# A change to a kernel

A Trainium2 kernel in Tile. Each change is traced through the code before it is run; then its result is given, and at the end why.

## The inputs

From the reference program:

~~~python
D_MODEL = 2048
BATCH = 1
SEQ = 512
DEPTH = 1
GRID_W = 64
MIX_WIDTH = D_MODEL
MLA_HEADS = 8
MLA_NOPE = 128
MLA_ROPE = 64
MLA_V = 128
MLA_Q_RANK = 512
MLA_KV_RANK = 256
ROPE_THETA = 10000.0
NA_HEADS = 8
NA_HEAD_DIM = 128
NA_ROWS_MAX = 8
NA_COLS = 16
D_FF = 4 * D_MODEL
Q_BLOCK = 128
NORM_EPS = 1e-6
MLA_WIDTH = MLA_HEADS * MLA_V
NA_WIDTH = NA_HEADS * NA_HEAD_DIM
MLA_QK = MLA_NOPE + MLA_ROPE
IN_COLS = MLA_Q_RANK + MLA_KV_RANK + MLA_ROPE + 3 * NA_WIDTH
kernel_name = "hybrid_mla_natten_sqrelu_block"
_drawn_inputs = setup_inputs
def setup_inputs(seed: int = 0) -> dict:
    key = jax.random.key(seed)
    ks = jax.random.split(key, 20)
    f32 = jnp.float32
    def nrm(k, shape, scale):
        return jax.random.normal(k, shape, f32) * scale
    def gain(k, n):
        return 1.0 + 0.02 * jax.random.normal(k, (DEPTH, n), f32)
    return {
        "x": jax.random.normal(ks[0], (BATCH, SEQ, D_MODEL), f32),
        "attn_norm_g": gain(ks[1], D_MODEL),
        "w_in": nrm(ks[2], (DEPTH, D_MODEL, IN_COLS), D_MODEL ** -0.5),
        "q_norm_g": gain(ks[3], MLA_Q_RANK),
        "w_uq": nrm(ks[4], (DEPTH, MLA_Q_RANK, MLA_HEADS * MLA_QK), MLA_Q_RANK ** -0.5),
        "kv_norm_g": gain(ks[5], MLA_KV_RANK),
        "w_ukv": nrm(ks[6], (DEPTH, MLA_KV_RANK, MLA_HEADS * (MLA_NOPE + MLA_V)), MLA_KV_RANK ** -0.5),
        "na_rpb": nrm(ks[7], (DEPTH, NA_HEADS, 2 * NA_ROWS_MAX - 1, 2 * NA_COLS - 1), 0.5),
        "mla_out_norm_g": gain(ks[8], MLA_WIDTH),
        "na_out_norm_g": gain(ks[9], NA_WIDTH),
        "w_out": nrm(ks[10], (DEPTH, MIX_WIDTH, D_MODEL), MIX_WIDTH ** -0.5),
        "mlp_norm_g": gain(ks[11], D_MODEL),
        "w_ff1": nrm(ks[12], (DEPTH, D_MODEL, D_FF), D_MODEL ** -0.5),
        "w_ff2": nrm(ks[13], (DEPTH, D_FF, D_MODEL), (1.5 * D_FF) ** -0.5),
        "final_norm_g": 1.0 + 0.02 * jax.random.normal(ks[14], (D_MODEL,), f32),
    }
def setup_inputs(seed=0):
    import zlib
    import numpy as np
    out = dict(_drawn_inputs(seed))
    spreads = {}
    factors = {'q_norm_g': 5.861,
     'kv_norm_g': 3.314,
     'mla_out_norm_g': 5.713,
     'na_out_norm_g': 5.424,
     'mlp_norm_g': 4.31,
     'final_norm_g': 2.8}
    for name, (base, spread) in spreads.items():
        noise = np.random.default_rng([zlib.crc32(name.encode()), seed]).standard_normal(out[name].shape)
        drawn = base * np.exp(spread * noise) if base else spread * noise
        out[name] = __import__('jax').numpy.asarray(drawn.astype(out[name].dtype))
    for name, factor in factors.items():
        out[name] = (out[name] * factor).astype(out[name].dtype)
    return out
~~~

## The kernel

This version passes the check below. Parts that the changes do not touch are left out, as marked.

~~~python
from contextlib import ExitStack
import numpy as np
import concourse.bass as bass
import concourse.tile as tile
from concourse import mybir
from concourse.masks import make_identity
from concourse._compat import with_exitstack
F32 = mybir.dt.float32
F32R = mybir.dt.float32r
AF = mybir.ActivationFunctionType
ALU = mybir.AluOpType
AX = mybir.AxisListType
PSUM = bass.MemoryType.PSUM
P = 128
D = 2048
S = 512
NM = S // P
DFF = 8192
QR, KVR, RP = 512, 256, 64
NCC = QR + KVR + RP
H = 8
# ... lines 22 to 24 left out
NA_SCALE = 128 ** -0.5
UNIT = 1024
CH = [512] + [1024] * 7 + [512]
NSP = 3
G_MLP, G_Q, G_KV, G_A, G_N, G_IN, G_END = 0, 16, 20, 22, 30, 38, 54
@with_exitstack
def block_kernel(ctx, tc, x, xT, w_c, w_ckv, w_qkv, w_uqn, w_uqr, w_ukv, rpb, gcols, w_out, w_ff1, w_ff2, w_ff2s, g_fin,
# ... lines 32 to 35 left out
    def open_pool(name, bufs=1, **kw):
        e = ExitStack()
        p = e.enter_context(tc.tile_pool(name=name, bufs=bufs, **kw))
        stacks[name] = e
        return p
    def close_pool(name):
        stacks.pop(name).close()
    const = open_pool("const", side="left")
    wp = open_pool("wp", side="left")
    ps_mm = open_pool("ps_mm", space=PSUM)
    ps_ax = open_pool("ps_ax", space=PSUM)
    def mmt(name):
        return ps_mm.tile([P, 512], F32, name=name, tag="mm", bufs=4)
    def sct(name):
        return ps_ax.tile([P, 512], F32, name=name, tag="sc", bufs=2)
    def trt(name):
        return ps_ax.tile([P, 512], F32, name=name, tag="tr", bufs=1)
    def pvt(name):
        return ps_ax.tile([P, 512], F32, name=name, tag="pv", bufs=1)
    def raw_unit(src, name):
        n = src.shape[-1]
        raw = wp.tile([P, UNIT], F32, name=name + "r", tag="raw", bufs=3)
        nc.sync.dma_start(out=raw[:, :n], in_=src)
        return raw[:, :n]
    def unit_bufs(name):
        return [wp.tile([P, UNIT], F32R, name=f"{name}{t}", tag=t, bufs=4) for t in ("hi", "lo")]
    def unit(src, k, name):
        raw = raw_unit(src, name)
        n = src.shape[-1]
        u = [t[:, :n] for t in unit_bufs(name)]
        split(u[0], u[1], raw)
        return [t.rearrange("p (k n) -> p k n", k=k) for t in u]
    def split(hi, lo, src, scale=None):
        if scale is None:
            nc.scalar.copy(hi, src)
            nc.vector.tensor_tensor(out=lo, in0=src, in1=hi.bitcast(F32), op=ALU.subtract)
        else:
            nc.scalar.activation(hi, src, AF.Copy, scale=scale)
            nc.vector.scalar_tensor_tensor(out=lo, in0=src, scalar=scale, in1=hi.bitcast(F32),
                                           op0=ALU.mult, op1=ALU.subtract)
    def mm3(ps, a, b, first, last):
        (ah, al), (bh, bl) = a, b
        nc.tensor.matmul(ps, ah, bh, start=first, stop=False)
        nc.tensor.matmul(ps, ah, bl, start=False, stop=False)
        nc.tensor.matmul(ps, al, bh, start=False, stop=last)
    def scaled_copy(i, dst, src, scale):
        if i % 2 == 0:
            nc.scalar.activation(dst, src, AF.Copy, scale=scale)
        else:
            nc.vector.tensor_scalar(out=dst, in0=src, scalar1=scale, scalar2=None, op0=ALU.mult)
    def pair(u, k, cs_):
        return tuple(t[:, k, cs_] for t in u)
    ident = const.tile([P, P], F32, name="ident")
    make_identity(nc, ident)
    nhalf = const.tile([P, 4], F32, name="nhalf")
    nc.gpsimd.memset(nhalf, -0.5)
    ones = const.tile([P, P], F32, name="ones")
    nc.gpsimd.memset(ones, 1.0)
    gc = const.tile([P, G_END], F32, name="gc")
    nc.scalar.dma_start(out=gc, in_=gcols)
    css = const.tile([P, 2, NM, RP // 2], F32, name="css")
    stat = const.tile([P, 96], F32, name="stat")
    def rstd(dst, ss, n, cnt):
        nc.vector.tensor_scalar(out=dst, in0=ss, scalar1=1.0 / n, scalar2=EPS, op0=ALU.mult, op1=ALU.add)
        nc.gpsimd.tensor_tensor(out=dst, in0=dst, in1=nhalf[:, :cnt], op=ALU.pow)
    HR = RP // 2
    KH = KD // 2
    SQ_, RQ_, SX, RX, SP, SS_ = 8, 12, 40, 4, 64, 68
    hpool = open_pool("hpool", side="right")
    AT = [[hpool.tile([P, 3, 256], F32R, name=f"AT{k}_{j}") for j in range(2)] for k in range(KH)]
    AS = [[hpool.tile([P, 4, 256], F32R, name=f"AS{k}_{j}") for j in range(2)] for k in range(KH)]
    lat = open_pool("lat", side="left")
    cn = lat.tile([P, NM, QR], F32, name="cn")
    ckn = lat.tile([P, NM, KVR + RP], F32, name="ckn")
# ... lines 110 to 140 stand in the diff
        TT(a12, a12, a11, ALU.subtract)
# ... lines 142 to 155 stand in the diff
        if pend is not None:
            sums(*pend)
# ... lines 158 to 171 stand in the diff
    sums(*pend)
    nc.scalar.dma_start(out=css, in_=cs)
# ... lines 174 to 188 stand in the diff
    g_d = tc.dram_tile([8, H, 47, 8], F32, name="g_d")
    b_d = tc.dram_tile([P, H, 256], F32, name="b_d")
    cq_d = tc.dram_tile([P, NM, QR], F32, name="cq_d")
    ckv_d = tc.dram_tile([P, NM, KVR], F32, name="ckv_d")
    kr_d = tc.dram_tile([P, NM, 2 * RP], F32, name="kr_d")
    q_d, k_d, v_d = ([tc.dram_tile([P, 1024], F32, name=f"{t}_d{p}") for p in range(4)] for t in "qkv")
    for qr in range(8):
        nc.gpsimd.dma_start(out=g_d[qr], in_=rpb[:, :, 7 - qr:15 - qr])
    for ql in range(16):
        nc.gpsimd.dma_start(out=b_d[ql * 8:(ql + 1) * 8],
                            in_=g_d[:, :, 15 - ql:47 - ql, :].rearrange("q h c r -> q h (c r)"))
    def opB(nm, src):
# ... lines 201 to 207 stand in the diff
                bh, bl = (t[:, kk] for t in bop)
                kw = dict(skip_group_check=True)
# ... lines 210 to 223 stand in the diff
        TT(v[0][:, :256], PY, m1, ALU.add)
        nc.scalar.copy(u2, PX)
        prod(PZ, "s1", opB(f"ot1{nm}", b11), True)
        nc.scalar.copy(z5, PZ)
        TT(b12, b22, b12, ALU.subtract)
        prod(PX, "s3", opB(f"ot3{nm}", b12), False)
        TT(v[1][:, 256:], PX, z5, ALU.add)
        prod(PZ, "s4", opB(f"ob22{nm}", b22), False)
        TT(v[1][:, :256], PZ, u2, ALU.add)
        TT(t2, b21, t2, ALU.subtract)
        prod(PX, "a22", opB(f"ot4{nm}", t2), False)
        return PX
# ... lines 236 to 242 stand in the diff
    def latents():
        for m in range(NM):
            nc.scalar.activation(jk, cn[:, m], AF.Square, accum_out=stat[:, SQ_ + m:SQ_ + m + 1])
        rstd(stat[:, RQ_:RQ_ + NM], stat[:, SQ_:SQ_ + NM], QR, NM)
        for m in range(NM):
            nc.scalar.activation(cn[:, m], cn[:, m], AF.Copy, scale=stat[:, RQ_ + m:RQ_ + m + 1])
        for m in range(NM):
            nc.scalar.activation(jk[:, :KVR], ckn[:, m, :KVR], AF.Square, accum_out=stat[:, 16 + m:17 + m])
        rstd(stat[:, 20:24], stat[:, 16:20], KVR, NM)
        for m in range(NM):
            c = ckn[:, m, :KVR]
            nc.scalar.activation(c, c, AF.Copy, scale=stat[:, 20 + m:21 + m])
        kt_ = jk.rearrange("p (j m r) -> p j m r", j=4, m=NM)
        x1, x2 = ckn[:, :, KVR:KVR + HR], ckn[:, :, KVR + HR:]
        for j, (a, f) in enumerate(((x1, css[:, 0]), (x2, css[:, 1]), (x1, css[:, 1]), (x2, css[:, 0]))):
            nc.vector.tensor_tensor(out=kt_[:, j], in0=a, in1=f, op=ALU.mult)
        nc.vector.tensor_tensor(out=krd[:, :, 0, :HR], in0=kt_[:, 0], in1=kt_[:, 1], op=ALU.subtract)
        nc.vector.tensor_tensor(out=krd[:, :, 0, HR:], in0=kt_[:, 2], in1=kt_[:, 3], op=ALU.add)
        nc.scalar.copy(krd[:, :, 1], krd[:, :, 0])
# ... lines 262 to 268 stand in the diff
        for nh in range(2):
            for kh in range(2):
                src = w_qkv[kh, 2 * i + nh]
                if nh == 0:
                    b.append(raw_unit(src, f"nb{kh}{nm}"))
                else:
                    t = nap.tile([P, UNIT], F32, name=f"nb{kh}1{nm}", tag="b1", bufs=2)
                    nc.sync.dma_start(out=t, in_=src)
                    b.append(t)
        def tile(t, w):
# ... lines 279 to 291 stand in the diff
            for g in range(2):
                t = sct(f"vt{p}_{g}").rearrange("p (m h d) -> p m h d", m=2, h=2)
                for mm in range(2):
                    m = 2 * g + mm
                    for h in range(2):
                        nc.tensor.transpose(t[:, mm, h], v[h][:, m * P:(m + 1) * P], ident)
                for mm in range(2):
                    m = 2 * g + mm
# ... lines 300 to 307 stand in the diff
    ssn = na.tile([P, S], F32, name="ssn")
    pbs = [na.tile([P, w], F32, name=f"pb{i}") for i, w in enumerate((256, 384, 384, 256))]
    nc.gpsimd.memset(pbs[0][:, 192:], 0.0)
    nc.gpsimd.memset(pbs[3][:, :64], 0.0)
    for i in (1, 2):
        nc.gpsimd.memset(pbs[i][:, :64], 0.0)
        nc.gpsimd.memset(pbs[i][:, 320:], 0.0)
    doff = (0, 64, 64, 64)
    k0s = (0, 64, 192, 320)
    nks = (192, 256, 256, 192)
    bvar = (0, 1, 1, 2)
# ... lines 319 to 325 stand in the diff
        nc.sync.dma_start(out=qT, in_=q_d[p][:, h2 * S:(h2 + 1) * S])
        nc.sync.dma_start(out=kT, in_=k_d[p][:, h2 * S:(h2 + 1) * S])
        nc.sync.dma_start(out=vn, in_=v_d[p].rearrange("p (m d) -> p m d", m=NM)[:, :, h2 * P:(h2 + 1) * P])
        bt = na.tile([P, 256], F32, name=f"bt{h}", tag="bt", bufs=1)
        nc.sync.dma_start(out=bt, in_=b_d[:, h, :])
# ... lines 331 to 360 stand in the diff
        nc.scalar.activation(og, po, AF.Copy, scale=gc[:, goff + h:goff + h + 1])
        if h == 0:
            nc.scalar.activation(ss, po, AF.Square)
        else:
            nc.scalar.activation(sq, po, AF.Square)
            nc.gpsimd.tensor_tensor(out=ss, in0=ss, in1=sq, op=ALU.add)
        nc.scalar.dma_start(out=dst[h * P:(h + 1) * P, :], in_=og)
    def token_rstd(ss, col, name):
        t = trt(name)
        for m in range(NM):
            nc.tensor.matmul(t[:, m:m + 1], ss[:, m * P:(m + 1) * P], ones[:, :1], start=True, stop=True)
# ... lines 372 to 385 stand in the diff
    qst = [qsp.tile([P, S], F32R, name=f"qst{h}") for h in range(H)]
    krh = qsp.tile([P, S], F32R, name="krh")
# ... lines 388 to 454 stand in the diff
        uq = unit(w_uqn[0, p], 4, f"wq{p}")
        return uq, unit(w_ukv[0, p], 2, f"wk{p}")
    def mla_qk(h, uq, u):
        h2 = h % 2
        pq = mmt(f"mq{h}")
        for k in range(4):
            mm3(pq, pair(uq, k, slice(h2 * P, (h2 + 1) * P)), tuple(c[:, k] for c in cq), k == 0, k == 3)
        qq = [att.tile([P, S], F32R, name=f"mqs{h}_{j}", tag=f"mq{j}", bufs=2) for j in range(2)]
        split(qq[0], qq[1], pq)
        pk = mmt(f"mk{h}")
        for k in range(2):
            mm3(pk, pair(u, k, slice(h2 * 256, h2 * 256 + 128)), tuple(c[:, k] for c in ckv), k == 0, k == 1)
        kk = [att.tile([P, S], F32R, name=f"mks{h}_{j}", tag=f"mk{j}", bufs=2) for j in range(2)]
        split(kk[0], kk[1], pk)
        return qq, kk
    def mla_v(p, u):
        v = [att.tile([P, NM, 256], F32R, name=f"mv{p}_{j}", tag=f"mv{j}", bufs=2) for j in range(2)]
        for m in range(NM):
            pv_ = mmt(f"mvp{p}_{m}")
            for k in range(2):
                mm3(pv_[:, :256].rearrange("p (h c) -> p h c", h=2), tuple(c[:, k, m * P:(m + 1) * P] for c in ckv),
                    tuple(t[:, k].rearrange("p (h c) -> p h c", h=2)[:, :, 128:] for t in u), k == 0, k == 1)
            split(v[0][:, m], v[1][:, m], pv_[:, :256])
        return v
    def mla_attn(p, h2, q, k, v):
        h = 2 * p + h2
        po = pvt(f"mo{h}")
        for half in range(2):
            pT = [att.tile([P, NM, 256], F32R, name=f"mpt{h}_{half}_{j}", tag=f"mpt{j}", bufs=2) for j in range(2)]
            for qh in range(2):
                i = 2 * half + qh
                isl = slice(i * P, (i + 1) * P)
                sp = sct(f"ms{h}_{i}")
                mm3(sp, tuple(t[:, isl] for t in q), k, True, False)
                nc.tensor.matmul(sp, qst[h][:, isl], krh, start=False, stop=False)
                nc.tensor.matmul(sp, qst[h][:RP, isl], krl, start=False, stop=True)
                st = att.tile([P, 4], F32, name=f"mst{h}_{i}", tag="mst", bufs=6)
                nc.vector.reduce_max(out=st[:, 0:1], in_=sp, axis=AX.X)
                nc.vector.tensor_scalar(out=st[:, 1:2], in0=st[:, 0:1], scalar1=-MLA_SCALE, scalar2=None, op0=ALU.mult)
                pb = att.tile([P, S], F32, name=f"mp{h}_{i}", tag="mp", bufs=3)
                nc.scalar.activation(pb, sp, AF.Exp, bias=st[:, 1:2], scale=MLA_SCALE, accum_out=st[:, 2:3])
                nc.vector.reciprocal(out=st[:, 3:4], in_=st[:, 2:3])
                nc.vector.tensor_scalar(out=pb, in0=pb, scalar1=st[:, 3:4], scalar2=None, op0=ALU.mult)
                t = trt(f"mt{h}_{i}")
                for b in range(NM):
                    nc.tensor.transpose(t[:, b * P:(b + 1) * P], pb[:, b * P:(b + 1) * P], ident)
                tv = t.rearrange("p (k n) -> p k n", k=NM)
                split(pT[0][:, :, qh * P:(qh + 1) * P], pT[1][:, :, qh * P:(qh + 1) * P], tv)
# ... lines 503 to 509 stand in the diff
        if h % 2 == 0:
            wts[p] = mla_weights(p)
        qks[h] = mla_qk(h, *wts[p])
# ... lines 513 to 520 stand in the diff
    def iot(name):
        return [iop.tile([P, UNIT], F32R, name=f"{name}_{j}", tag=f"io{j}", bufs=4) for j in range(2)]
    def load_T(src, i, name):
        t = [v.rearrange("p (k n) -> p k n", k=2) for v in iot(f"{name}{i}")]
        raw = wp.tile([P, UNIT], F32, name=f"{name}{i}r", tag="raw", bufs=3)
        rv = raw.rearrange("p (k n) -> p k n", k=2)
        nc.sync.dma_start(out=rv, in_=src.rearrange("(h p) n -> p h n", p=P)[:, 2 * i:2 * i + 2, :])
        split(t[0], t[1], rv)
        return t
    def out_half(aT, koff, n, evac, after=None, before=None):
        ps = [mmt(f"wo{koff}_{n}_{m}") for m in range(NM)]
        for g in range(4):
            u = unit(w_out[koff // 2 + g, n], 2, f"wo{koff}_{n}_{g}")
            for j in range(2):
                k = 2 * g + j
                for m in range(NM):
                    mm3(ps[m], tuple(t[:, j, m * P:(m + 1) * P] for t in aT[g]), pair(u, j, slice(0, 512)), k == 0, k == H - 1)
            if after is not None:
                after(g)
        if before is not None:
            before()
        for m in range(NM):
            evac(m, ps[m])
    aT = []
    X = []
    nT = [load_T(n_d, i, "nT") for i in range(4)]
    def load_X(n):
        for m in range(NM):
            nc.sync.dma_start(out=X[n][m], in_=x[m * P:(m + 1) * P, n * 512:(n + 1) * 512])
    def swap_pools():
        token_rstd(ssa, RA, "ra")
        close_pool("att")
        close_pool("qsp")
        xpool = open_pool("xpool", side="left")
        X.extend([xpool.tile([P, 512], F32, name=f"X{n}_{m}") for m in range(NM)] for n in range(4))
        load_X(0)
    for n in range(4):
        if n > 0:
            load_X(n)
        def ev(m, ps, n=n):
            xs = X[n][m]
            nc.vector.scalar_tensor_tensor(out=xs, in0=ps, scalar=stat[:, RN + m:RN + m + 1], in1=xs, op0=ALU.mult, op1=ALU.add)
        out_half(nT, 8, n, ev, (lambda g: aT.append(load_T(a_d, g, "aT"))) if n == 3 else None, swap_pools if n == 0 else None)
    ops1 = open_pool("ops1", side="right")
    hrp = open_pool("hrp", side="right")
    hr = hrp.tile([P, 8, S], F32, name="hr")
    hs_ = [hrp.tile([P, S], F32, name=f"hs{m}") for m in range(NM)]
    x_d = [tc.dram_tile([S, 512], F32, name=f"x_d{n}") for n in range(4)]
    ssx = const.tile([P, NM, 4], F32, name="ssx")
    ST = 48
    A = {k: [None, None] for k in ("a11", "a12", "a22", "s1", "s2", "s3", "s4")}
    def opt(pool, nm, g):
        if pool is iop:
            A[nm][g] = [v.rearrange("p (k n) -> p k n", k=4) for v in iot(f"{nm}_{g}")]
        else:
            A[nm][g] = [pool.tile([P, 4, 256], F32R, name=f"{nm}_{g}_{j}") for j in range(2)]
        return A[nm][g]
    def mix(n, t, pools, pool4):
        g = n % 2
        gks = [gc[:, G_MLP + 4 * n + j:G_MLP + 4 * n + j + 1] for j in range(4)]
# ... lines 581 to 608 left out
        def rest(pool):
# ... lines 610 to 613 left out
    for n in range(4):
        def ev(m, ps, n=n):
# ... lines 616 to 641 left out
        rest = mix(n, t, *((ops1, ops1) if n < 3 else (iop, rk)))
# ... lines 643 to 650 left out
    R2 = 32
    es = stat[:, ST + 8:ST + 8 + NM]
    nc.vector.reciprocal(out=es, in_=stat[:, ST:ST + NM])
# ... lines 654 to 656 left out
    nc.vector.reciprocal(out=stat[:, R2:R2 + NM], in_=stat[:, R2:R2 + NM])
# ... lines 658 to 673 left out
    def getA(a, kk):
        return tuple(t[:, kk % 4] for t in A[a][kk // 4])
    def ff1_pair(i):
# ... lines 677 to 679 left out
        t2 = sb(rk, "t2", i, UNIT, 1) if i else wp.tile([P, UNIT], F32, name="t2_0", tag="raw", bufs=3)
        PX = strassen_t(f"_{i}", getA, b, sb(rk, "m1", i, 256, 1), lambda t, w: sb(rk, t, i, w, 1), v, t2)
# ... lines 682 to 687 left out
        if strassen(c):
            a11, a21, a12, a22 = (vt[:, j * 256:(j + 1) * 256] for j in range(4))
            st = sb(vp, "sv", i, UNIT, 2)
            s1, s2, s3, s4 = (st[:, j * 256:(j + 1) * 256] for j in range(4))
# ... lines 692 to 707 left out
    F, SS = {}, {}
# ... lines 709 to 726 left out
        raw = fsp.tile([P, UNIT], F32, name=f"sr{c}_{q}", tag="fr", bufs=2)
# ... lines 728 to 731 left out
    def fk(c, k, m):
        nk = CH[c] // 256
# ... lines 734 to 742 left out
    def plain(c, n, k0, hook):
        ps = [f2t(f"f2_{c}_{n}_{m}") for m in range(NM)]
# ... lines 745 to 758 left out
    def sprod(ps, c, a, b, first):
        kw = dict(skip_group_check=True)
        src = (F if a[0] == "a" else SS)[c]
        for mm in range(2):
# ... lines 763 to 771 left out
    def spair(c, j, hook):
        nm = f"{c}_{j}"
        kg = 2 * (c - 1)
        def ld(kh, nh):
            src = w_ff2s[kg + kh, 2 * j + nh]
# ... lines 777 to 786 left out
        PX, PY, PZ = (half(f2t(f"s{x}{nm}")) for x in "xyz")
        t2 = fsp.tile([P, UNIT], F32, name=f"st2_{nm}", tag="st2", bufs=1)
# ... lines 789 to 811 left out
    k0 = 0
    for q in range(2):
        load_f(0, q)
    for c in range(NC_ - 1):
        nf = [(load_f, c + 1, q) for q in range(CH[c + 1] // 256)]
        ns_ = [(load_s, c + 1, q) for q in range(4)] if strassen(c + 1) else []
        def pop(lst):
            if lst:
                f, *a = lst.pop(0)
                f(*a)
# ... lines 822 to 838 left out
    for n in range(4):
        for g in range(2):
            src = w_ff2[k0 // 256 + g, n]
# ... lines 842 to 854 left out
    RF = 36
# ... lines 856 to 866 left out
    for m in range(NM):
        jk = lpool.tile([P, S], F32, name=f"fj{m}", tag="fj", bufs=1)
# ... lines 869 to 871 left out
        for n in range(4):
            ps = f2t(f"f2l_{m}_{n}")
            for k in range(4):
                mm3(ps, fk(NC_ - 1, k, m), pair(us[n, k // 2], k % 2, slice(0, 512)), k == 0, k == 3)
            xs = xf[n]
            nc.vector.scalar_tensor_tensor(out=xs, in0=ps, scalar=stat[:, R2 + m:R2 + m + 1], in1=xs, op0=ALU.mult, op1=ALU.add)
            nc.scalar.activation(jk, xs, AF.Square, accum_out=ssx[:, m, n:n + 1])
            if n < 3:
                TT(xs, xs, gF[:, n * 512:(n + 1) * 512], ALU.mult)
        r = stat[:, RF + m:RF + m + 1]
        nc.vector.reduce_sum(out=r, in_=ssx[:, m], axis=AX.X)
        rstd(r, r, D, 1)
        for n in (0, 3, 1, 2):
            sl = slice(n * 512, (n + 1) * 512)
            xs = xf[n]
            if n == 3:
                nc.vector.scalar_tensor_tensor(out=xs, in0=xs, scalar=r, in1=gF[:, sl], op0=ALU.mult, op1=ALU.mult)
# ... lines 889 to 891 left out
    for name in ("lpool", "fpool", "iop", "sfp", "ps_ax", "ps_mm", "wp", "const"):
        close_pool(name)
def _constants():
    t = np.arange(S)
    pos = ((t % 8) * 64 + t // 8).astype(np.float32)
    half = RP // 2
    inv = (np.float32(10000.0) ** (-np.arange(half, dtype=np.float32) / np.float32(half))).astype(np.float32)
    ang = (pos[:, None] * inv[None, :]).astype(np.float32)
    cs = np.stack([np.cos(ang), np.sin(ang)]).astype(np.float32)
    cs = np.ascontiguousarray(cs.reshape(2, NM, P, half).transpose(2, 0, 1, 3))
    mask = np.zeros((P, 3, 256), np.float32)
    ql = np.arange(P)[:, None] // 8
    j = np.arange(256)[None, :] // 8
    for v, (col, kcol) in enumerate(((ql, j - 8), (16 + ql, 8 + j), (48 + ql, 40 + j))):
        st = np.clip(col - 8, 0, 48)
        ok = (kcol >= st) & (kcol < st + 16)
        mask[:, v] = np.where(ok, 0.0, -1e30)
    return cs, mask
def kernel(**inputs):
    import concourse.bacc as bacc
    from concourse.bass_utils import run_bass_kernel_spmd
    a = {k: np.asarray(v) for k, v in inputs.items()}
# ... lines 914 to 916 left out
    rp = np.zeros((H, 47, 15), np.float32)
    rp[:, 8:39, :] = rpb.transpose(0, 2, 1)
    cs, mask = _constants()
    xp = a["x"].reshape(8, 64, D).transpose(1, 0, 2).reshape(S, D)
    gcols = np.concatenate([cols(a[n][0]) for n in ("mlp_norm_g", "q_norm_g", "kv_norm_g", "mla_out_norm_g", "na_out_norm_g", "attn_norm_g")], axis=1)
    def pack(w, k, n):
        kk, nn = w.shape
        return w.reshape(kk // (k * P), k, P, nn // n, n).transpose(0, 3, 2, 1, 4).reshape(kk // (k * P), nn // n, P, k * n)
    w2, r0 = [], 0
    for ch in CH:
        w2.append(a["w_ff2"][0][r0:r0 + ch].reshape(ch // 256, 2, P, D).transpose(1, 0, 2, 3).reshape(ch, D))
        r0 += ch
    w2 = np.concatenate(w2)
# ... lines 930 to 936 stand in the diff
        "w_uqn": pack(w_uq[:, :, :P].reshape(QR, H * P), 4, 256), "w_uqr": pack(w_uq[:, :, P:].reshape(QR, H * RP), 2, 512),
        "w_ukv": pack(a["w_ukv"][0], 2, 512),
        "rpb": rp, "gcols": gcols, "w_out": pack(a["w_out"][0], 2, 512), "w_ff1": pack(a["w_ff1"][0], 8, P),
        "w_ff2": pack(w2, 2, 512), "w_ff2s": pack(w2[512:DFF - 512, :NSP * 512], 4, 256), "g_fin": a["final_norm_g"], "cs": cs, "mask": mask,
    }
    nc = bacc.Bacc("TRN2", target_bir_lowering=False, num_devices=1)
    arrays, args = {}, []
    for name, v in feeds.items():
        v = np.ascontiguousarray(v)
        arrays[f"in_{name}_dram"] = v
        args.append(nc.dram_tensor(f"in_{name}_dram", v.shape, mybir.dt.from_np(v.dtype), kind="ExternalInput").ap())
    args.append(nc.dram_tensor("out_0_dram", (S, D), F32, kind="ExternalOutput").ap())
    with tile.TileContext(nc) as tc:
# ... lines 950 to 952 left out
    return np.ascontiguousarray(y.reshape(64, 8, D).transpose(1, 0, 2)).reshape(1, S, D)
~~~

## The check

Each version is built for the chip and then run in the instruction-level simulator with its race detector on. The run must end, and the outputs must be finite and agree with the reference within bounds. A version can fail by a data race, a semaphore race, a deadlock, NaN or inf, wrong values, a read of memory that it has not written, or a refusal by the build. The simulator fills memory that was never written with NaN and refuses most reads of bytes that still belong to an earlier tile. Tile gives a tile its slot at its first write; tiles of one tag take their slots in the order in which the code first writes them, while other ready work may be reordered; a deadlock over slots is found when the kernel is built. The race detector takes semaphore waits and drains, with what follows from them, as order. Queue order serves between TensorE's matmuls and transposes, except in the row-tile case below; on another engine it does not order a compute instruction's write after an earlier compute instruction's read, whatever the distance. It also counts as data races, when nothing orders them, two engines on one PSUM bank and 32-partition quadrant, reads included; two matmuls from different row tiles of one tiling mode into one bank and quadrant; and two Pool instructions in which different Q7 cores both read or both write the same 16 partitions, the cores being counted from each operand's start partition. A wait on an engine's compute instruction covers its earlier compute instructions. Most reads of SBUF or PSUM bytes last written under another tensor's name are refused, padding included.

## Change 1, to the kernel above

~~~diff
--- before.py
+++ after.py
@@ -110,31 +110,29 @@
     krd = lat.tile([P, NM, 2, RP], F32, name="krd")
     jk = lat.tile([P, QR], F32, name="jk")
     ln = open_pool("ln", side="left")
-    def square_sum(i, dst, src, junk):
-        nc.scalar.activation(junk, src, AF.Square, accum_out=dst)
-    def spread(name, col, ps):
-        for m in range(NM):
-            dg = ln.tile([P, P], F32, name=f"{name}{m}", tag="dg", bufs=2)
-            nc.vector.tensor_scalar(out=dg, in0=ident, scalar1=stat[:, col + m:col + m + 1], scalar2=None, op0=ALU.mult)
-            nc.tensor.matmul(ps[:, m * P:(m + 1) * P], ones, dg, start=True, stop=True)
-    xv = x.rearrange("(m p) n -> p m n", p=P)
-    xc = ln.tile([P, NM, 256], F32, name="xc", tag="xn", bufs=1)
-    nc.sync.dma_start(out=xc, in_=xv[:, :, :256])
-    rB = ln.tile([P, 4, 256], F32, name="rB")
-    for m in range(NM):
-        square_sum(m, stat[:, SP + m:SP + m + 1], xc[:, m], xc[:, m])
-    rstd(stat[:, SS_:SS_ + NM], stat[:, SP:SP + NM], 256, NM)
+    rB = ln.tile([P, S], F32, name="rB")
+    SO = (2, 3, 0, 1)
+    def load_xT(k):
+        t = ln.tile([P, 4, 256], F32, name=f"xt{k}", tag="xt", bufs=4)
+        for j in range(2 if k == 0 else 1):
+            w = 2 if k == 0 else 4
+            nc.sync.dma_start(out=t[:, j * w:(j + 1) * w], in_=xT[k].rearrange("p (b n) -> p b n", b=4)[:, j * w:(j + 1) * w])
+        return t
+    xt0 = load_xT(0)
+    ab = ln.tile([P, S], F32, name="ab")
+    x0 = xt0[:, :2].rearrange("p b n -> p (b n)")
+    nc.vector.scalar_tensor_tensor(out=ab, in0=x0, scalar=-1.0, in1=x0, op0=ALU.mult, op1=ALU.max)
     rt_ = mmt("rbt")
-    spread("dg", SS_, rt_)
-    rt2 = rt_.rearrange("p (h n) -> p h n", h=2)
-    nc.vector.tensor_copy(out=rB[:, 1:3], in_=rt2[:, 0:1].broadcast_to([P, 2, 256]))
-    nc.vector.tensor_copy(out=rB[:, 0:4:3], in_=rt2[:, 1:2].broadcast_to([P, 2, 256]))
+    nc.tensor.matmul(rt_, ones, ab, start=True, stop=True)
+    nc.vector.tensor_scalar(out=ab, in0=rt_, scalar1=1.0 / P, scalar2=1e-3, op0=ALU.mult, op1=ALU.add)
+    nc.vector.reciprocal(out=rB, in_=ab)
+    rB3 = rB.rearrange("p (b n) -> p b n", b=2)
     pcs = [mmt(f"pc{m}") for m in range(NM)]
     pks = [(sct, sct, trt, pvt)[m](f"pk{m}")[:, :KVR + RP] for m in range(NM)]
     def TT(out, a, b, op):
         nc.vector.tensor_tensor(out=out, in0=a, in1=b, op=op)
     def sums(k, xt):
-        a21, a11, a12, a22 = (xt[:, b] for b in range(4))
+        a21, a11, a22, a12 = (xt[:, b] for b in range(4))
         TT(a22, a21, a22, ALU.add)
         TT(a21, a11, a21, ALU.subtract)
         TT(a11, a22, a11, ALU.subtract)
@@ -142,14 +140,13 @@
         split(AS[k][0], AS[k][1], xt)
     pend = None
     for k in range(KH):
-        xt = ln.tile([P, 4, 256], F32, name=f"xt{k}", tag="xt", bufs=4)
-        nc.sync.dma_start(out=xt, in_=xT[k].rearrange("p (b n) -> p b n", b=4))
+        xt = load_xT(k) if k else xt0
         u = unit(w_c[k, 0], 2, f"wc{k}")
         u2 = unit(w_ckv[k, 0], 2, f"wk{k}")
         for j in range(2):
             nc.vector.scalar_tensor_tensor(out=xt[:, 2 * j:2 * j + 2], in0=xt[:, 2 * j:2 * j + 2],
                                            scalar=gc[:, G_IN + k + KH * j:G_IN + k + KH * j + 1],
-                                           in1=rB[:, 2 * j:2 * j + 2], op0=ALU.mult, op1=ALU.mult)
+                                           in1=rB3, op0=ALU.mult, op1=ALU.mult)
         a21 = [ln.tile([P, 256], F32R, name=f"a21_{k}_{j}", tag=f"a21{j}", bufs=2) for j in range(2)]
         split(AT[k][0], AT[k][1], xt[:, 1:4])
         split(a21[0], a21[1], xt[:, 0])
@@ -158,14 +155,14 @@
         pend = (k, xt)
         xn = ln.tile([P, 1024], F32, name=f"xn{k}", tag="xn", bufs=1)
         nc.sync.dma_start(out=xn, in_=x[(k // 2) * P:(k // 2 + 1) * P, (k % 2) * 1024:(k % 2 + 1) * 1024])
-        square_sum(k, stat[:, SX + k:SX + k + 1], xn, xn)
+        nc.scalar.activation(xn, xn, AF.Square, accum_out=stat[:, SX + k:SX + k + 1])
         for j in range(2):
             for m in range(NM):
                 ms = slice(m % 2 * P, (m % 2 + 1) * P)
                 if j == 0 and m > 1:
                     a = tuple(t[:, ms] for t in a21)
                 else:
-                    a = tuple(t[:, (m // 2 + 1 if j else 0), ms] for t in AT[k])
+                    a = tuple(t[:, (2 - m // 2 if j else 0), ms] for t in AT[k])
                 st, sp_ = k == 0 and j == 0, k == KH - 1 and j == 1
                 mm3(pcs[m], a, pair(u, j, slice(0, QR)), st, sp_)
                 mm3(pks[m], a, pair(u2, j, slice(0, KVR + RP)), st, sp_)
@@ -174,15 +171,21 @@
     nc.vector.reduce_sum(out=stat[:, RX:RX + NM], in_=stat[:, SX:SX + 2 * NM].rearrange("p (m j) -> p m j", j=2), axis=AX.X)
     r_ = stat[:, RX:RX + NM]
     nc.vector.tensor_scalar(out=r_, in0=r_, scalar1=1.0 / D, scalar2=EPS, op0=ALU.mult, op1=ALU.add)
+    nc.gpsimd.tensor_tensor(out=r_, in0=r_, in1=nhalf[:, :NM], op=ALU.pow)
+    rc = mmt("rc")
+    for m in range(NM):
+        nc.tensor.matmul(rc[:, m:m + 1], rB[:, SO[m] * P:(SO[m] + 1) * P], ident[:, :1], start=True, stop=True)
+    nc.vector.reciprocal(out=stat[:, SS_:SS_ + NM], in_=rc[:, :NM])
     TT(r_, r_, stat[:, SS_:SS_ + NM], ALU.mult)
-    TT(r_, r_, stat[:, SS_:SS_ + NM], ALU.mult)
-    nc.gpsimd.tensor_tensor(out=r_, in0=r_, in1=nhalf[:, :NM], op=ALU.pow)
     for m in range(NM):
         scaled_copy(m, cn[:, m], pcs[m], stat[:, RX + m:RX + m + 1])
     for m in range(NM):
         scaled_copy(m + 1, ckn[:, m], pks[m], stat[:, RX + m:RX + m + 1])
     rt_ = mmt("rhot")
-    spread("dh", RX, rt_)
+    for m in range(NM):
+        dg = ln.tile([P, P], F32, name=f"dg{m}", tag="dg", bufs=2)
+        nc.vector.tensor_scalar(out=dg, in0=ident, scalar1=stat[:, RX + m:RX + m + 1], scalar2=None, op0=ALU.mult)
+        nc.tensor.matmul(rt_[:, m * P:(m + 1) * P], ones, dg, start=True, stop=True)
     close_pool("ln")
     n_d = tc.dram_tile([P * H, S], F32, name="n_d")
     a_d = tc.dram_tile([P * H, S], F32, name="a_d")
@@ -201,7 +204,15 @@
         u = unit_bufs(nm)
         split(u[0], u[1], src)
         return [t.rearrange("p (k n) -> p k n", k=8) for t in u]
-    def strassen_t(nm, getA, b, m1, tile, v, t2, mid=None):
+    now, tasks = [0], []
+    def hook():
+        now[0] += 1
+        while tasks and tasks[0][0] <= now[0]:
+            tasks.pop(0)[2]()
+    def at(due, fn):
+        tasks.append((due, len(tasks), fn))
+        tasks.sort(key=lambda t: t[:2])
+    def strassen_t(nm, getA, b, m1, tile, v, t2):
         def prod(ps, a, bop, first):
             for kk in range(8):
                 ah, al = getA(a, kk)
@@ -210,14 +221,13 @@
                 nc.tensor.matmul(ps, bh, ah, start=first and kk == 0, stop=False, **kw)
                 nc.tensor.matmul(ps, bh, al, start=False, stop=False, **kw)
                 nc.tensor.matmul(ps, bl, ah, start=False, stop=kk == 7, **kw)
+            hook()
         b11, b21, b12, b22 = b
         PX, PY, PZ = mmt(f"px{nm}")[:, :256], mmt(f"py{nm}")[:, :256], mmt(f"pz{nm}")[:, :256]
         prod(PX, "a11", opB(f"ob11{nm}", b11), True)
         u2, z5 = tile("u2", 256), tile("z5", 256)
         nc.scalar.copy(m1, PX)
         prod(PY, "a12", opB(f"ob21{nm}", b21), True)
-        if mid is not None:
-            mid()
         TT(b11, b12, b11, ALU.subtract)
         TT(t2, b22, b11, ALU.subtract)
         prod(PX, "s2", opB(f"ot2{nm}", t2), False)
@@ -236,7 +246,7 @@
     nap = open_pool("nap", side="right")
     rho = nap.tile([P, S], F32, name="rho")
     nc.vector.tensor_copy(out=rho, in_=rt_)
-    HA = {"a11": (0, AT), "a12": (1, AT), "a22": (2, AT), "s3": (0, AS), "s2": (1, AS), "s4": (2, AS), "s1": (3, AS)}
+    HA = {"a11": (0, AT), "a12": (2, AT), "a22": (1, AT), "s3": (0, AS), "s2": (1, AS), "s4": (3, AS), "s1": (2, AS)}
     def getH(a, kk):
         b, t = HA[a]
         return tuple(w[:, b] for w in t[kk])
@@ -262,7 +272,7 @@
         nc.sync.dma_start(out=cq_d, in_=cn)
         nc.sync.dma_start(out=ckv_d, in_=ckn[:, :, :KVR])
         nc.sync.dma_start(out=kr_d, in_=krd.rearrange("p m d r -> p m (d r)"))
-    def na_proj(which, p, mid):
+    def na_proj(which, p):
         i = which * 4 + p
         nm = f"_{which}{p}"
         b = []
@@ -279,13 +289,13 @@
             return nap.tile([P, w], F32, name=f"n{t}{nm}", tag=t, bufs=1)
         vt = nap.tile([P, 1024], F32, name=f"nv{nm}", tag="v", bufs=2)
         v = [vt[:, h * 512:(h + 1) * 512] for h in range(2)]
-        PX = strassen_t(nm, getH, b, tile("m1", 256), tile, v, tile("t2", UNIT), mid)
+        PX = strassen_t(nm, getH, b, tile("m1", 256), tile, v, tile("t2", UNIT))
         if which < 2:
             nc.scalar.copy(v[0][:, 256:], PX)
             vv = vt.rearrange("p (h n) -> p h n", h=2)
             TT(vv, vv, rho.unsqueeze(1).broadcast_to([P, 2, S]), ALU.mult)
             nc.scalar.dma_start(out=(q_d, k_d)[which][p], in_=vt)
-            return None
+            return
         nc.scalar.copy(v[0][:, 256:], PX)
         def rest():
             vn = nap.tile([P, NM, 256], F32, name=f"vn{p}", tag="v", bufs=2)
@@ -300,8 +310,8 @@
                     nc.scalar.activation(vn[:, m].rearrange("p (h d) -> p h d", h=2), t[:, mm], AF.Copy,
                                          scale=stat[:, RX + m:RX + m + 1])
             nc.scalar.dma_start(out=v_d[p], in_=vn.rearrange("p m d -> p (m d)"))
-        return rest
-    vT = [na_proj(2, 0, None)]
+        at(now[0] + 2, rest)
+    na_proj(2, 0)
     latents()
     close_pool("lat")
     na = open_pool("na", side="left")
@@ -319,7 +329,7 @@
     boff = (64, 0, 0, 0)
     blk0 = (0, 0, 1, 2)
     nblk = (2, 3, 3, 2)
-    def na_attn(h):
+    def na_load(h):
         p, h2 = h // 2, h % 2
         qT, kT = (na.tile([P, S], F32, name=f"n{t}{h}", tag=f"n{t}", bufs=1) for t in "qk")
         vn = na.tile([P, NM, P], F32, name=f"nvn{h}", tag="nv", bufs=1)
@@ -331,30 +341,46 @@
         bm = na.tile([P, 3, 256], F32, name=f"bm{h}", tag="bm", bufs=1)
         nc.sync.dma_start(out=bm, in_=mask)
         nc.gpsimd.tensor_tensor(out=bm, in0=bm, in1=bt.unsqueeze(1).broadcast_to([P, 3, 256]), op=ALU.add)
-        po = pvt(f"no{h}")
+        return h, qT, kT, vn, bm
+    def na_steps(h, t0, gap):
+        d = {}
+        def start():
+            d["in"] = na_load(h)
+        at(t0 - 3, start)
         for i in range(4):
-            nk, k0 = nks[i], k0s[i]
-            sp = sct(f"ns{h}_{i}")
-            nc.tensor.matmul(sp[:, :nk], qT[:, i * P:(i + 1) * P], kT[:, k0:k0 + nk], start=True, stop=True)
-            pb = pbs[i]
-            pd = pb[:, doff[i]:doff[i] + nk]
-            nc.vector.scalar_tensor_tensor(out=pd, in0=sp[:, :nk], scalar=NA_SCALE,
-                                           in1=bm[:, bvar[i], boff[i]:boff[i] + nk], op0=ALU.mult, op1=ALU.add)
-            st = na.tile([P, 3], F32, name=f"nst{h}_{i}", tag="nst", bufs=4)
-            nc.vector.tensor_reduce(out=st[:, 0:1], in_=pd, axis=AX.X, op=ALU.max, negate=True)
-            nc.scalar.activation(pd, pd, AF.Exp, bias=st[:, 0:1], scale=1.0, accum_out=st[:, 1:2])
-            nc.vector.reciprocal(out=st[:, 2:3], in_=st[:, 1:2])
-            nc.vector.tensor_scalar(out=pd, in0=pd, scalar1=st[:, 2:3], scalar2=None, op0=ALU.mult)
-            tp = trt(f"nt{h}_{i}")
-            nb = nblk[i]
-            for b in range(nb):
-                nc.tensor.transpose(tp[:, b * P:(b + 1) * P], pb[:, b * P:(b + 1) * P], ident)
-            pT = na.tile([P, 384], F32, name=f"npt{h}_{i}", tag="npt", bufs=2)
-            nc.scalar.copy(pT[:, :nb * P], tp[:, :nb * P])
-            for b in range(nb):
-                nc.tensor.matmul(po[:, i * P:(i + 1) * P], vn[:, blk0[i] + b],
-                                 pT[:, b * P:(b + 1) * P], start=(b == 0), stop=(b == nb - 1))
-        finish_head(na, po, h, G_N, ssn, n_d, "n", 1)
+            t = t0 + int(i * gap)
+            def s1(i=i):
+                _, qT, kT, vn, bm = d["in"]
+                nk, k0 = nks[i], k0s[i]
+                sp = sct(f"ns{h}_{i}")
+                nc.tensor.matmul(sp[:, :nk], qT[:, i * P:(i + 1) * P], kT[:, k0:k0 + nk], start=True, stop=True)
+                pd = pbs[i][:, doff[i]:doff[i] + nk]
+                nc.vector.scalar_tensor_tensor(out=pd, in0=sp[:, :nk], scalar=NA_SCALE,
+                                               in1=bm[:, bvar[i], boff[i]:boff[i] + nk], op0=ALU.mult, op1=ALU.add)
+                st = na.tile([P, 3], F32, name=f"nst{h}_{i}", tag="nst", bufs=4)
+                nc.vector.tensor_reduce(out=st[:, 0:1], in_=pd, axis=AX.X, op=ALU.max, negate=True)
+                nc.scalar.activation(pd, pd, AF.Exp, bias=st[:, 0:1], scale=1.0, accum_out=st[:, 1:2])
+                nc.vector.reciprocal(out=st[:, 2:3], in_=st[:, 1:2])
+                nc.vector.tensor_scalar(out=pd, in0=pd, scalar1=st[:, 2:3], scalar2=None, op0=ALU.mult)
+            def s2(i=i):
+                tp = trt(f"nt{h}_{i}")
+                nb = nblk[i]
+                for b in range(nb):
+                    nc.tensor.transpose(tp[:, b * P:(b + 1) * P], pbs[i][:, b * P:(b + 1) * P], ident)
+                d[i] = na.tile([P, 384], F32, name=f"npt{h}_{i}", tag="npt", bufs=2)
+                nc.scalar.copy(d[i][:, :nb * P], tp[:, :nb * P])
+            def s3(i=i):
+                if i == 0:
+                    d["po"] = pvt(f"no{h}")
+                po, nb, vn = d["po"], nblk[i], d["in"][3]
+                for b in range(nb):
+                    nc.tensor.matmul(po[:, i * P:(i + 1) * P], vn[:, blk0[i] + b],
+                                     d[i][:, b * P:(b + 1) * P], start=(b == 0), stop=(b == nb - 1))
+                if i == 3:
+                    finish_head(na, po, h, G_N, ssn, n_d, "n", 1)
+            at(t, s1)
+            at(t + 2, s2)
+            at(t + 3, s3)
     def finish_head(pool, po, h, goff, ss, dst, tag, bufs=2):
         sq = pool.tile([P, S], F32, name=f"{tag}sq{h}", tag="fsq", bufs=1)
         og = pool.tile([P, S], F32, name=f"{tag}og{h}", tag="fog", bufs=bufs)
@@ -372,14 +398,12 @@
         nc.vector.tensor_scalar(out=stat[:, col:col + NM], in0=t[:, :NM], scalar1=1.0 / (H * P), scalar2=EPS, op0=ALU.mult, op1=ALU.add)
         nc.gpsimd.tensor_tensor(out=stat[:, col:col + NM], in0=stat[:, col:col + NM], in1=nhalf[:, :NM], op=ALU.pow)
     RN, RA, R2, RF = 24, 28, 32, 36
-    mid = vT[0]
     for p in range(4):
         for which in (2, 0, 1):
             if (p, which) != (0, 2):
-                mid = na_proj(which, p, mid)
-        if p > 0:
-            for h2 in range(2):
-                na_attn(2 * p - 2 + h2)
+                na_proj(which, p)
+        for h2 in range(2):
+            na_steps(2 * p + h2, now[0] + 4 + 8 * h2, 2)
     close_pool("nap")
     close_pool("hpool")
     qsp = open_pool("qsp", side="right")
@@ -388,67 +412,63 @@
     krl = qsp.tile([RP, S], F32R, name="krl")
     cq = [qsp.tile([P, 4, S], F32R, name=f"cq{j}") for j in range(2)]
     ckv = [qsp.tile([P, 2, S], F32R, name=f"ckv{j}") for j in range(2)]
-    ln = open_pool("ln", side="right")
+    ln = open_pool("ln", side="left")
     cn = ln.tile([P, NM, QR], F32, name="cnl")
     ckn = ln.tile([P, NM, KVR], F32, name="cknl")
     krs = ln.tile([P, NM, 2 * RP], F32, name="krs")
     nc.sync.dma_start(out=cn, in_=cq_d)
     nc.sync.dma_start(out=ckn, in_=ckv_d)
     nc.sync.dma_start(out=krs, in_=kr_d)
+    hook()
+    hook()
     for k in range(4):
-        t = (trt, pvt)[k % 2](f"ct{k}")
+        t = sct(f"ct{k}")
         for m in range(NM):
             nc.tensor.transpose(t[:, m * P:(m + 1) * P], cn[:, m, k * P:(k + 1) * P], ident)
         split(cq[0][:, k], cq[1][:, k], t, gc[:, G_Q + k:G_Q + k + 1])
+    hook()
+    for k in range(2):
+        t = sct(f"kt{k}")
+        for m in range(NM):
+            nc.tensor.transpose(t[:, m * P:(m + 1) * P], ckn[:, m, k * P:(k + 1) * P], ident)
+        split(ckv[0][:, k], ckv[1][:, k], t, gc[:, G_KV + k:G_KV + k + 1])
+    hook()
+    t = sct("krt")
+    for m in range(NM):
+        nc.tensor.transpose(t[:, m * P:(m + 1) * P], krs[:, m], ident)
+    nc.scalar.copy(krh, t)
+    nc.vector.tensor_tensor(out=krl, in0=t[:RP], in1=krh[:RP].bitcast(F32), op=ALU.subtract)
     urs = []
     for g in range(2):
         raw = raw_unit(w_uqr[g, 0], f"wr{g}")
         hi, lo = unit_bufs(f"wr{g}")
         split(hi, lo, raw)
         urs.append((hi, lo))
-    pr = []
+    qrn = ln.tile([P, NM, H, 2, 2, HR], F32, name="qrn")
     for m in range(NM):
-        pt = (mmt, sct)[m % 2](f"pr{m}")
+        pt = mmt(f"pr{m}")
         for k in range(4):
             mm3(pt, tuple(c[:, k, m * P:(m + 1) * P] for c in cq),
                 tuple(t[:, (k % 2) * 512:(k % 2 + 1) * 512] for t in urs[k // 2]), k == 0, k == 3)
-        pr.append(pt)
-    for k in range(2):
-        t = (trt, pvt)[k](f"kt{k}")
-        for m in range(NM):
-            nc.tensor.transpose(t[:, m * P:(m + 1) * P], ckn[:, m, k * P:(k + 1) * P], ident)
-        split(ckv[0][:, k], ckv[1][:, k], t, gc[:, G_KV + k:G_KV + k + 1])
-    t = trt("krt")
-    for m in range(NM):
-        nc.tensor.transpose(t[:, m * P:(m + 1) * P], krs[:, m], ident)
-    nc.scalar.copy(krh, t)
-    nc.vector.tensor_tensor(out=krl, in0=t[:RP], in1=krh[:RP].bitcast(F32), op=ALU.subtract)
-    qrn = ln.tile([P, NM, H, 2, 2, HR], F32, name="qrn")
-    for m in range(NM):
-        pv_ = pr[m].rearrange("p (h d r) -> p h d r", h=H, d=2)
+        hook()
+        pv_ = pt.rearrange("p (h d r) -> p h d r", h=H, d=2)
         cb = css[:, 0, m].unsqueeze(1).broadcast_to([P, H, HR])
         sb_ = css[:, 1, m].unsqueeze(1).broadcast_to([P, H, HR])
-        tt = [ln.tile([P, H, HR], F32, name=f"rt{m}_{j}", tag=f"rt{j}", bufs=1) for j in range(4)]
-        for j, (d, f) in enumerate(((0, cb), (1, sb_), (0, sb_), (1, cb))):
-            nc.vector.tensor_tensor(out=tt[j], in0=pv_[:, :, d], in1=f, op=ALU.mult)
-        nc.vector.tensor_tensor(out=qrn[:, m, :, 0, 0], in0=tt[0], in1=tt[1], op=ALU.subtract)
-        nc.vector.tensor_tensor(out=qrn[:, m, :, 0, 1], in0=tt[2], in1=tt[3], op=ALU.add)
+        for d, (f0, f1, op) in enumerate(((cb, sb_, ALU.subtract), (sb_, cb, ALU.add))):
+            o = qrn[:, m, :, 0, d]
+            tmp = ln.tile([P, H, HR], F32, name=f"rt{m}_{d}", tag="rt", bufs=2)
+            nc.vector.tensor_tensor(out=o, in0=pv_[:, :, 0], in1=f0, op=ALU.mult)
+            nc.vector.tensor_tensor(out=tmp, in0=pv_[:, :, 1], in1=f1, op=ALU.mult)
+            nc.vector.tensor_tensor(out=o, in0=o, in1=tmp, op=op)
         nc.scalar.copy(qrn[:, m, :, 1], qrn[:, m, :, 0])
-    def rope_T():
-        for h in range(H):
-            t = (pvt, trt)[h % 2](f"qt{h}")
-            for m in range(NM):
-                nc.tensor.transpose(t[:, m * P:(m + 1) * P],
-                                    qrn[:, m, h].rearrange("p e d r -> p (e d r)"), ident)
-            nc.scalar.copy(qst[h], t)
-            lo = qst[h][RP:]
-            nc.vector.tensor_tensor(out=lo, in0=t[RP:], in1=lo.bitcast(F32), op=ALU.subtract)
-    na_attn(6)
-    rope_T()
-    close_pool("ln")
-    na_attn(7)
-    token_rstd(ssn, RN, "rn")
-    close_pool("na")
+    def rope_T(h):
+        t = sct(f"qt{h}")
+        for m in range(NM):
+            nc.tensor.transpose(t[:, m * P:(m + 1) * P], qrn[:, m, h].rearrange("p e d r -> p (e d r)"), ident)
+        nc.scalar.copy(qst[h], t)
+        lo = qst[h][RP:]
+        nc.vector.tensor_tensor(out=lo, in0=t[RP:], in1=lo.bitcast(F32), op=ALU.subtract)
+    RN, RA, R2, RF = 24, 28, 32, 36
     att = open_pool("att", side="right")
     ssa = att.tile([P, S], F32, name="ssa")
     def mla_weights(p):
@@ -503,7 +523,7 @@
             for b in range(NM):
                 mm3(po[:, half * 256:(half + 1) * 256], tuple(t[:, b, h2 * P:(h2 + 1) * P] for t in v),
                     tuple(t[:, b] for t in pT), b == 0, b == NM - 1)
-        finish_head(att, po, h, G_A, ssa, a_d, "a")
+        finish_head(att, po, h, G_A, ssa, a_d, "a", 1)
     wts, vs, qks = {}, {}, {}
     def mla_proj(h):
         p = h // 2
@@ -513,8 +533,19 @@
         if h % 2 == 0:
             vs[p] = mla_v(p, wts[p][1])
     mla_proj(0)
+    hook()
+    mla_proj(1)
+    hook()
     for h in range(H):
-        if h + 1 < H:
+        rope_T(h)
+        hook()
+    close_pool("ln")
+    while tasks:
+        hook()
+    token_rstd(ssn, RN, "rn")
+    close_pool("na")
+    for h in range(H):
+        if 0 < h < H - 1:
             mla_proj(h + 1)
         mla_attn(h // 2, h % 2, *qks[h], vs[h // 2])
     iop = open_pool("iop", side="left")
@@ -930,7 +961,7 @@
     w_in, w_uq = a["w_in"][0], a["w_uq"][0].reshape(QR, H, QK)
     kperm = np.arange(D).reshape(2, D // 256, P).transpose(1, 0, 2).reshape(-1)
     xh = xp.T.reshape(2, D // 256, P, S)
-    xh = np.concatenate([xh[0][:, :, S // 2:], xh[0][:, :, :S // 2], xh[1]], axis=2)
+    xh = np.concatenate([xh[0][:, :, S // 2:], xh[0][:, :, :S // 2], xh[1][:, :, S // 2:], xh[1][:, :, :S // 2]], axis=2)
     feeds = {
         "x": xp, "xT": xh,
         "w_c": pack(w_in[kperm, :QR], 2, QR), "w_ckv": pack(w_in[kperm, QR:NCC], 2, KVR + RP), "w_qkv": pack(w_in[:, NCC:], 8, P),
~~~

### Trace

1. Diff in order.
 - `ln` start: the per-token scale becomes `rB` [128,512], from `mean|x|` of the first feature block. Tags `xn`, `dg` change, `xt` (4) is now first written by `xt0`. PSUM tag `mm` still serves `rbt`.
 - `sums`: blocks 2 and 3 swap names; `AT`, `AS` and `HA` indices and `xh` on the host follow.
 - `k` loop: `load_xT(k) if k else xt0`, `in1=rB3`, plain activation for the sum of squares, `2 - m // 2` index.
 - After the loop: `pow` moves before the products, a new PSUM tile `rc = mmt("rc")`, four one-column matmuls, a reciprocal into `stat[:, SS_:]`, one multiply instead of two.
 - `strassen_t`: `hook()` after each product, `mid` removed; `at`, `tasks`.
 - `na_proj`, `na_load`, `na_steps`: neighbourhood attention is cut into tasks; tags `nq`, `nk`, `nv`, `bm`, `npt`, PSUM `sc`, `tr`, `pv`.
 - Latent reload: `ln` now on the left, transposes in `sct`, tag `rt` (2), `rope_T(h)`.
 - MLA: `fog` bufs 1, `mla_proj(0)` and `(1)` early, a drain of `tasks`, pool closings.
 - Host: `xh` concatenation.

2. Host layout. `xh` becomes [half 0, tokens 256-511], [half 0, tokens 0-255], [half 1, tokens 256-511], [half 1, tokens 0-255], so the row stays 4*256 = 1024. `a21, a11, a22, a12` matches. For j=0 the scale multiplies blocks 0 and 1, for j=1 blocks 2 and 3, each in token order (second half, first half), which is the order of `rB3`. This closes.

3. Does each lhs choose the right block? `AT[k]` holds `xt[:, 1:4]`, so index 0 is a11, 1 is a22, 2 is a12. For j=1, m=0,1 give `2 - 0 = 2`, a12, tokens 0-255; m=2,3 give 1, a22, tokens 256-511. `HA` has a12 at 2 and a22 at 1. In `AS`, slot 2 now holds the former slot 3 combination: `TT(a22, a21, a22)` is in block 2 and `"s1": (2, AS)`; block 3 holds the result of `TT(a12, a12, a11, ALU.subtract)` and `"s4": (3, AS)`. The swap is consistent.

4. The scale. `ab` is max(-x, x), `ones` has K=128, M=128, `ab` has N=512, one bank of 2 KiB. `rt_` holds the sum over 128 features on every partition. `rB = 1/(sum/128 + 1e-3)` is positive and finite. The split load writes blocks 0-1 before `x0` is read, and blocks 2-3 before the j=1 scaling. `ab` is rewritten after the matmul reads it, with the data dependency through `rt_` as order. VectorE takes one PSUM input there, which is legal.

5. Arithmetic of the correction. Old: ((ms+eps)*ss^2)^-0.5 = rstd/ss. New: (ms+eps)^-0.5 times 1/rB. `rc[:, m]` is `rB[:, SO[m]*P...].T @ ident[:, :1]`, which is row 0 of `rB` for that token block. For m=0, SO[0]=2, columns 256-383 of `rB`, tokens 0-127; for m=3, SO[3]=1, columns 128-255, tokens 384-511. The values are right if `rc` can be computed.

6. Can `rc` obtain a slot? The tag is
 `return ps_mm.tile([P, 512], F32, name=name, tag="mm", bufs=4)`.
 First writes under `mm` in code order: `rbt` takes slot 0; `pc0`, `pc1`, `pc2` take slots 1, 2, 3; `pc3` waits for `rbt`. The last reader of `rbt` is `nc.vector.tensor_scalar(out=ab, in0=rt_, ...)`, independent of any `pc`, so slot 0 is freed and `pc3` takes it. NM = 512 // 128 = 4, so `pc0` to `pc3` now hold all four slots. `pks` draw from `sc`, `sc`, `tr`, `pv`, which are other tags, and give no room to `mm`.

7. Loop trips. At k=0, j=0 `st` is true and the accumulations start. At k=4 they continue. At k=7, j=1 `sp_` is true and they end. No `pc` is read inside the loop, so none is released there. Their only readers are
 `scaled_copy(m, cn[:, m], pcs[m], stat[:, RX + m:RX + m + 1])`.
 The sixth tile of the tag is `rc`, first written by
 `nc.tensor.matmul(rc[:, m:m + 1], ...)`, and this write stands before those copies. It needs one of the four `pc` tiles to be released.

8. Could the copy of `pc0` run ahead of `rc`, since other ready work may be reordered? The copy reads `stat[:, RX + m]` as its scale. That column was last written by `TT(r_, r_, stat[:, SS_:SS_ + NM], ALU.mult)` with `r_ = stat[:, RX:RX + NM]`. The TT reads `stat[:, SS_:SS_ + NM]`, written by `nc.vector.reciprocal(out=stat[:, SS_:SS_ + NM], in_=rc[:, :NM])`, which reads `rc`. The chain is:
 - matmul into `rc` waits for release of a `pc` tile;
 - that release waits for its `scaled_copy`;
 - the copy waits for the TT;
 - the TT waits for the reciprocal;
 - the reciprocal waits for the matmul into `rc`.
 Every link is a true read-after-write or the slot rule. No reordering breaks it.

9. Could the old form have had the same cycle, making this count wrong? In the old code `spread("dg", SS_, rt_)` filled `rbt` before the `pc` tiles were written, and `SS_` came from `rstd` in SBUF. After the loop the next `mm` tile was `rhot`, first written after the copies of `pcs`, which could run. Only `pc0` to `pc3` were live when the scale was formed. The new `rc` is a fifth simultaneous holder. The count therefore agrees with the passing code and exceeds four only with the change.

10. Could a spare bank help? `mm` 4, `sc` 2, `tr` 1, `pv` 1 make 8 banks, and PSUM has 8 banks per partition by the Trainium skill's "PSUM — Partial Sum Buffer". The tag has exactly its 4 slots. The `pks` tiles also wait for the same `r_`, so they are stuck too.

11. Remaining places. `rest` in `na_proj` is due two products later, like the old `mid` call after the `a12` product. Its `vn` with tag `v` (2) may wait for the older `vt`, whose release depends only on transposes into `sct` tiles, so no cycle is seen there. The opening lines of `prod`'s product sequence are partly left out, so the exact hook count is not formed.

12. `na_steps`: for h2=0, `s1` falls at t0, t0+2, t0+4, t0+6 and the last `s3` at t0+9; the next head's start is at t0+8-3 = t0+5. Its `nq`, `nk`, `bm` (1 slot) wait for `s1` of i=3 and its `nv` for `s3` of i=3. Those steps read only the earlier head's inputs. The first `s3` of the next head is at t0+11, after `finish_head` at t0+9, so `pv` (1) is free in code order.

13. Pools: `ln` is opened on the left above `na` and closed before `na`; `att` lies above `qsp` on the right. The closing order is stack-like. The task list is drained by `while tasks` before `token_rstd(ssn, ...)`, so `ssn` is complete.

14. Weighing. Layout, scale and later schedule close as far as the printed lines reach. The slot cycle of steps 6 to 8 is met in the first phase, holds on every schedule, and is of the kind that is found while the kernel is built. The forecast is a deadlock over the `mm` slots, with `rc` waiting for `pc0` to `pc3`.

Verdict before the run: it deadlocks (chance of passing: 3 in 100).

### Result

The version deadlocked.

~~~text
DeadlockException: Deadlock detected!
Tile nb1_00r_1126 (needed by I-1127, InstDMACopy from kernel.py::58) is waiting for a slot of tag 'raw' of pool 'wp' (bufs=3); all of that tag's slots are held by nb0_00r_1124, nb0_20r_856, nb1_20r_858.
Tile rc_777 (needed by I-778, InstMatmult from kernel.py::177) is waiting for a slot of tag 'mm' of pool 'ps_mm' (bufs=4); all of that tag's slots are held by pc0_135, pc1_136, pc2_137, pc3_138.
If the tiles on a line above must be live at the same time, raise bufs= for their tag or give some of them another tag.
  line 980, in kernel: with tile.TileContext(nc) as tc:
~~~

## Trying a fix

Steps 6 to 8 found this: `rc_777` is `rc`, and `pc0_135` to `pc3_138` hold all four `mm` slots. The `raw` line, `nb1_00r_1126` behind `nb0_00r_1124`, `nb0_20r_856` and `nb1_20r_858`, likely follows, since their projections need `mm` tiles for `PX`, `PY`, `PZ`.

~~~diff
--- before.py
+++ after.py
@@ -128,4 +128,8 @@
     nc.vector.reciprocal(out=rB, in_=ab)
     rB3 = rB.rearrange("p (b n) -> p b n", b=2)
+    rc = mmt("rc")
+    for m in range(NM):
+        nc.tensor.matmul(rc[:, m:m + 1], rB[:, SO[m] * P:(SO[m] + 1) * P], ident[:, :1], start=True, stop=True)
+    nc.vector.reciprocal(out=stat[:, SS_:SS_ + NM], in_=rc[:, :NM])
     pcs = [mmt(f"pc{m}") for m in range(NM)]
     pks = [(sct, sct, trt, pvt)[m](f"pk{m}")[:, :KVR + RP] for m in range(NM)]
@@ -173,8 +177,4 @@
     nc.vector.tensor_scalar(out=r_, in0=r_, scalar1=1.0 / D, scalar2=EPS, op0=ALU.mult, op1=ALU.add)
     nc.gpsimd.tensor_tensor(out=r_, in0=r_, in1=nhalf[:, :NM], op=ALU.pow)
-    rc = mmt("rc")
-    for m in range(NM):
-        nc.tensor.matmul(rc[:, m:m + 1], rB[:, SO[m] * P:(SO[m] + 1) * P], ident[:, :1], start=True, stop=True)
-    nc.vector.reciprocal(out=stat[:, SS_:SS_ + NM], in_=rc[:, :NM])
     TT(r_, r_, stat[:, SS_:SS_ + NM], ALU.mult)
     for m in range(NM):
~~~

`rc` is now the second `mm` tile, after `rbt`. Both are read without any `pc`, so `pc2` and `pc3` can take their slots. The reciprocal stays in `stat` columns 68 to 71, which the printed loop does not write. The same values reach the final multiply, and no tile or byte is added. The remaining risk lies in the rescheduled attention, which the first deadlock may have hidden. Chance of passing: 80 in 100.

The patched version passed the check.

The run confirms that the moved `rc` block removes the deadlock, that the `raw` wait went with it, and that the rescheduled attention builds and agrees with the reference; the patched version was not run on a chip. It cures the fault and keeps all of the change. It gives up some freedom at the start: `pc2` and `pc3` now wait for the last readers of `rbt` and `rc`, where before only `pc3` waited, for `rbt`. No other printed place needs mending.

## Why change 1 failed

The rule comes from the message and the stated slot rule: a tile gets its slot at its first write, and a tag has `bufs` slots, so a tile cannot wait for a slot whose holders are released only by work that needs that tile. Before the change the scale in `stat[:, SS_:SS_ + NM]` came from sums in SBUF, ahead of the accumulators, so no new `mm` tile stood between them and their copies.

On a chip. The build stops while the instructions are being ordered, so no program exists and nothing reaches a chip.

The trace in hindsight. The forecast was right, by the real cause; steps 6 to 8 decided it, and step 9 rightly showed that the old `spread` left no fifth holder. Two later steps hold false sentences. Step 12 says of the steps that `nq`, `nk`, `nv` and `bm` wait on that they "read only the earlier head's inputs". `s1` also reads and writes the shared `pbs[i]`, and `s3` reads `d[i]` and writes `po`. Step 11 says that the product sequence is partly left out, but it is printed in full: `a11`, `a12`, `s2`, `s1`, `s3`, `s4`, `a22`, so seven hooks for each projection. Step 11 also says that the release of the older `vt` before `vn` depends only on transposes. From `p` = 1 on, that older tile is the `vt` of the preceding `which` = 1 projection, and its store into `k_d` is its last reader; the `vt` that `rest` transposes is the newer one. The patched version keeps these tasks and passes, which settles their open doubts for the check.

To carry over. When a new PSUM tile is added under a tag whose slots are all held by open accumulators, check whether the instructions that release those accumulators depend on the new tile; if they do, let its first write and last read come before the accumulators take all the slots, or, where PSUM has room, raise `bufs=` for the tag or give some of the tiles another tag.
